# A change to a kernel

A Trainium2 kernel in raw Bass. Each change is traced through the code before it is run; then its result is given, and at the end why.

## The inputs

From the reference program:

~~~python
D_MODEL = 2048
BATCH = 1
SEQ = 1024
DEPTH = 1
DEC_BATCH = 8
DEC_SEQ = 8
PAST_LEN = 1024
PAGE_SIZE = 128
HEAD_DIM = 128
DIL_PAIRS = ((128, 1), (512, 4), (2048, 16))
N_GROUPS_A = len(DIL_PAIRS)
HEADS_PER_GROUP_A = 4
N_QH_A = N_GROUPS_A * HEADS_PER_GROUP_A
N_KVH_A = HEADS_PER_GROUP_A
WIDTH_A = HEADS_PER_GROUP_A * HEAD_DIM
WINDOW_MAX = 2048
N_QH_B = 8
N_KVH_B = 2
WIDTH_B = N_QH_B * HEAD_DIM
N_IDX_HEADS = 4
IDX_DIM = 64
TOPK_MAX = 256
BLOCK = 128
ROPE_THETA = 10000.0
EPS = 1e-6
SPLIT_SIZES = (N_QH_A * HEAD_DIM, N_KVH_A * HEAD_DIM, N_KVH_A * HEAD_DIM, WIDTH_A,
               N_QH_B * HEAD_DIM, N_KVH_B * HEAD_DIM, N_KVH_B * HEAD_DIM, WIDTH_B,
               N_IDX_HEADS * IDX_DIM, IDX_DIM, N_IDX_HEADS, D_MODEL, D_MODEL)
D_IN = sum(SPLIT_SIZES)
kernel_name = 'hybrid_dilated_dsa_gated_decode_step'
_drawn_inputs = setup_inputs
def setup_inputs(seed: int = 0) -> dict:
    key = jax.random.key(seed)
    ks = jax.random.split(key, 20)
    n_pages = PAST_LEN // PAGE_SIZE
    n_pool = (5 * DEC_BATCH * n_pages + 3) // 4
    win_buf = min(WINDOW_MAX, PAST_LEN)
    def nrm(k, shape, s=1.0):
        return s * jax.random.normal(k, shape, jnp.float32)
    page_table = jax.random.permutation(ks[7], n_pool)[: DEC_BATCH * n_pages].reshape(DEC_BATCH, n_pages).astype(jnp.int32)
    return {
        'x_prompt': nrm(ks[0], (BATCH, SEQ, D_MODEL)),
        'x_sample': nrm(ks[1], (DEC_BATCH, DEC_SEQ, D_MODEL)),
        'cache_win_k': nrm(ks[2], (DEPTH, DEC_BATCH, win_buf, N_KVH_A, HEAD_DIM)),
        'cache_win_v': nrm(ks[3], (DEPTH, DEC_BATCH, win_buf, N_KVH_A, HEAD_DIM)),
        'cache_k': nrm(ks[4], (DEPTH, n_pool, PAGE_SIZE, N_KVH_B, HEAD_DIM)),
        'cache_v': nrm(ks[5], (DEPTH, n_pool, PAGE_SIZE, N_KVH_B, HEAD_DIM)),
        'cache_idx_k': nrm(ks[6], (DEPTH, n_pool, PAGE_SIZE, IDX_DIM)),
        'page_table': page_table,
        'c_prompt': nrm(ks[8], (BATCH, D_MODEL)),
        'c_sample': nrm(ks[9], (DEC_BATCH, D_MODEL)),
        'g_norm': 1.0 + nrm(ks[10], (DEPTH, D_MODEL), 0.02),
        'w_ada': nrm(ks[11], (DEPTH, D_MODEL, 3 * D_MODEL), D_MODEL ** -0.5),
        'b_ada': nrm(ks[12], (DEPTH, 3 * D_MODEL), 0.02),
        'w_in': nrm(ks[13], (DEPTH, D_MODEL, D_IN), D_MODEL ** -0.5),
        'w_pa': nrm(ks[14], (DEPTH, WIDTH_A, D_MODEL), WIDTH_A ** -0.5),
        'w_pb': nrm(ks[15], (DEPTH, WIDTH_B, D_MODEL), WIDTH_B ** -0.5),
        'w_out': nrm(ks[16], (DEPTH, D_MODEL, D_MODEL), D_MODEL ** -0.5),
        'g_final': 1.0 + nrm(ks[17], (D_MODEL,), 0.02),
    }
def setup_inputs(seed=0):
    import zlib
    import numpy as np
    out = dict(_drawn_inputs(seed))
    spreads = {}
    factors = {'g_norm': 3.166, 'g_final': 2.826}
    for name, (base, spread) in spreads.items():
        noise = np.random.default_rng([zlib.crc32(name.encode()), seed]).standard_normal(out[name].shape)
        drawn = base * np.exp(spread * noise) if base else spread * noise
        out[name] = __import__('jax').numpy.asarray(drawn.astype(out[name].dtype))
    for name, factor in factors.items():
        out[name] = (out[name] * factor).astype(out[name].dtype)
    return out
~~~

## The kernel

This version passes the check below. Parts that the changes do not touch are left out, as marked.

~~~python
from contextlib import ExitStack
import numpy as np
import concourse.bass as bass
from concourse import mybir
F32 = mybir.dt.float32
F32R = mybir.dt.float32r
BF16 = mybir.dt.bfloat16
I32 = mybir.dt.int32
ALU = mybir.AluOpType
ACT = mybir.ActivationFunctionType
AX = mybir.AxisListType.X
P = 128
# ... lines 13 to 21 left out
PAGES = PAST // P
POOL_PAGES = 80
HD = 128
HA, HB, KVB, GRP = 4, 8, 2, 3
# ... lines 26 to 100 left out
def decode_step(nc, ins, outs, scr):
    ctx = ExitStack()
    with ctx:
# ... lines 104 to 108 left out
        banks = ctx.enter_context(nc.psum_tensor("banks", [P, 8, 512], F32))
# ... lines 110 to 318 left out
        def leave_act(act, t, par, earlier, func, b0=0):
# ... lines 320 to 324 left out
        def leave_rotated(dve, t, par, earlier, rotated, half, rows=P, plain=0, between=None, b0=0):
# ... lines 326 to 883 left out
        TA = NKA // P
# ... lines 885 to 919 left out
        k_landed = [sem(f"k_landed{i}") for i in range(2)]
# ... lines 921 to 923 left out
        st_done = sem("st_done")
        kp_act = sem("kp_act")
        kp_dve = sem("kp_dve")
# ... lines 927 to 947 left out
        RAW = 16 * (5 + PAGES)
        KU = 10
        KA_U = HA * TA // 4
        KEY_BANK = (6, 7, 4, 5, 6, 7, 6, 7, 0, 1)
        BY_ACT, BY_DVE = (0, 1, 4, 6, 7), (2, 3, 5, 8, 9)
        KC = KU // 2
# ... lines 954 to 975 left out
        def load_keys(sp, b, par):
            used = b >= 2
            load_rows(sp, b, par, (win_k, "cache_win_k"), (pool_k, "cache_k"), k_landed,
                      b * KU - 2 * KU + KA_U if used else 0, b * KU - KU if used else 0)
# ... lines 980 to 1041 left out
        def act_sample(act):
            def keys_out(s, groups):
                for j in groups:
                    act.wait_ge(st_done, s * KU + (j + 1))
                    nc.scalar.copy(kp_t[:, j * 512:(j + 1) * 512], banks[:, KEY_BANK[j], :]).then_inc(kp_act, 1)
# ... lines 1047 to 1069 left out
            for h in range(HA):
                nc.vector.tensor_copy(o_s[:, h, bass.ds(b * NT, NT)],
                                      banks[:, bank, h * (32 + NT):h * (32 + NT) + NT])
            nc.vector.tensor_copy(o_s[:, HA:, bass.ds(b * NT, NT)],
                                  banks[:, bank, P:P + SMP].rearrange("p (m n) -> p m n", n=NT)).then_inc(os_out, 1)
        def rows_out(dve, b):
            dve.wait_ge(ra_set, b + 1)
            dve.wait_ge(pva_done, b + 1)
            nc.vector.tensor_scalar(oa_row[:], banks[:, 1, 0:HD], row_s[:, RA:RA + 1], None, ALU.mult)\
                .then_inc(o_row_set, 1)
            dve.wait_ge(rb_set, b + 1)
            dve.wait_ge(so_done, b + 1)
            nc.vector.tensor_scalar(ob_row[:], banks[0:SMP, 3, 0:HD], row_s[0:SMP, RB:RB + 1], None, ALU.mult)\
                .then_inc(o_row_set, 1)
        def dve_sample(dve):
            def keys_out(s, groups):
                for j in groups:
                    dve.wait_ge(st_done, s * KU + (j + 1))
                    nc.vector.tensor_copy(kp_t[:, j * 512:(j + 1) * 512], banks[:, KEY_BANK[j], :]).then_inc(kp_dve, 1)
            nc.vector.memset(mx_col[:], 0.0).then_inc(mx_cleared, 1)
            keys_out(0, BY_DVE)
            dve.wait_ge(mx_cleared, 1)
            def body(b, par, half, last):
                col1 = lambda c, r0=0, r1=96: row_s[r0:r1, c:c + 1]
                def link(ins_, sem_, per, k):
                    ins_.then_inc(sem_, 1)
                    dve.wait_ge(sem_, b * per + k)
                dve.wait_ge(sa_done, b + 1)
                link(nc.vector.tensor_reduce(mx_col[:, 0:1], flat(0, P, NKA + SMP), AX, ALU.max), sa_step, 4, 1)
                link(nc.vector.transpose(mx_row[:], mx_col[:]), sa_step, 4, 2)
                link(nc.vector.tensor_reduce(mx_top[:], mx_row[:, 0:GRP * NT].rearrange("p (g t) -> p t g", g=GRP),
                                             AX, ALU.max), sa_step, 4, 3)
                link(nc.vector.tensor_scalar(nm_row[:].rearrange("p (g t) -> p g t", t=NT),
                                             mx_top[:, None, :].to_broadcast([P, 4, NT]), -SCALE, None, ALU.mult),
                     sa_step, 4, 4)
                if not isinstance(b, int) or b >= 1:
                    dve.wait_ge(ea_done, b)
                nc.vector.transpose(nm_col[:], nm_row[:]).then_inc(nma_set, 1)
                if not last:
                    keys_out(b + 1, BY_DVE[0:3])
                if not isinstance(b, int) or b >= 1:
                    outputs_out(dve, b - 1, 2)
                dve.wait_ge(sb_done, b + 1)
                link(nc.vector.tensor_reduce(col1(MXB, 0, SMP), flat(3, SMP, NK), AX, ALU.max), sb_step, 1, 1)
                nc.vector.tensor_scalar(col1(NMB, 0, SMP), col1(MXB, 0, SMP), -SCALE, None, ALU.mult)\
                    .then_inc(nmb_set, 1)
                if not last:
                    keys_out(b + 1, BY_DVE[3:])
                dve.wait_ge(eb_done, b + 1)
                nc.vector.reciprocal(col1(RB, 0, SMP), col1(LB, 0, SMP)).then_inc(rb_set, 1)
                dve.wait_ge(pa_turned, b + 1)
                nc.vector.tensor_copy(pa_t[:, 0:TA, :], banks[:, 6, 0:TA * 32].rearrange("p (c r) -> p c r", c=TA))
                nc.vector.tensor_copy(pa_t[0:SMP, TA, :], banks[0:SMP, 6, TA * 32:(TA + 1) * 32]).then_inc(pa_out, 1)
                dve.wait_ge(la_sum, b + 1)
                nc.vector.reciprocal(col1(RA, 0, P), banks[:, 2, 256:257]).then_inc(ra_set, 1)
                if last:
                    lower_o(dve, 0, 0)
                else:
                    rows_out(dve, b)
            each_sequence(dve, body)
            dve_merge(dve)
        def pe_sample(pe):
            def turn_keys(s, par, groups):
                for j in groups:
                    if j == 4:
                        pe.wait_ge(kp_act, s * KC + 1)
                    if j == 5:
                        pe.wait_ge(kp_act, s * KC + 2)
                    if j == 6:
                        pe.wait_ge(kp_act, s * KC + 3)
                    if j == 7:
                        pe.wait_ge(kp_dve, s * KC + 3)
                    for q in range(4):
                        x = 4 * j + q
                        if x < HA * TA:
                            src = win_k[par][:, x % TA, x // TA * HD:(x // TA + 1) * HD]
                        else:
                            y = x - HA * TA
                            src = pool_k[par][:, y % PAGES, y // PAGES * HD:(y // PAGES + 1) * HD]
                        tr = nc.tensor.transpose(banks[:, KEY_BANK[j], q * P:(q + 1) * P], src, ident[:])
# ... lines 1150 to 1158 stand in the diff
            def strips():
                return (0, 512, 0), (512, 1024, 1), (1024, NK, 2)
# ... lines 1161 to 1168 stand in the diff
                        pe.wait_ge(o_row_set, b * 2 - 1)
                    for h in range(HA):
                        keys = kp_t[:, h * NKA + a:h * NKA + z] if a < NKA else k_s[:, h, :]
                        nc.tensor.matmul(banks[32 * h:32 * h + 32, bank, c0:c0 + z - a], qa_own[:, par, h, :], keys,
                                         start=(c0 == 0), stop=False, skip_group_check=True)
                for a, z, bank in ((0, 512, 0), (512, NKA, 1), (NKA, NKA + SMP, 1)):
                    c0 = a - 512 * bank
                    mask = mask_sb[:, a:z] if a < NKA else maskn[:, par, :]
                    mm = nc.tensor.matmul(banks[:, bank, c0:c0 + z - a], identb[:], mask, start=False, stop=True,
                                          skip_group_check=True)
                mm.then_inc(sa_done, 1)
# ... lines 1180 to 1185 stand in the diff
                for a, z, bank in strips():
                    if bank and not last:
                        pe.wait_ge(kp_dve, b * KC + (KC + bank))
                    for kv in range(KVB):
                        keys = (kp_t[:, KB0 + kv * PAST + a:KB0 + kv * PAST + z] if a < PAST
                                else k_s[:, HA + kv, :])
                        nc.tensor.matmul(banks[32 * kv:32 * kv + 32, 3 + bank, 0:z - a],
                                         qb_own[:, par, 4 * kv:4 * kv + 4, :].rearrange("p h t -> p (h t)"), keys,
                                         start=True, stop=False, skip_group_check=True)
                for a, z, bank in strips():
                    mm = nc.tensor.matmul(banks[0:SMP, 3 + bank, 0:z - a], rep_own[:, par, :], keep_sb[:, a:z],
                                          start=False, stop=True, skip_group_check=True)
                mm.then_inc(sb_done, 1)
                pe.wait_ge(ea_done, b + 1)
                if not last:
                    turn_keys(b + 1, 1 - par, range(KA_U, KU))
                    pe.wait_ge(kp_act, b * KC + (KC + 4))
                for c in range(TA + 1):
                    n = min(P, NKA + SMP - c * P)
                    tr = nc.tensor.matmul(banks[0:n, 6, c * 32:(c + 1) * 32], pa_s[:, c * P:c * P + n], same[:, 0:32],
                                          start=True, stop=True)
                tr.then_inc(pa_turned, 1)
                pe.wait_ge(eb_done, b + 1)
                if not first:
                    pe.wait_ge(os_out, b)
                nc.tensor.matmul(banks[:, 2, 256:257], same[:], row_s[:, LA:LA + 1], start=True, stop=True)\
                    .then_inc(la_sum, 1)
                for c in range(PAGES):
                    nc.tensor.transpose(banks[:, 7, c * SMP:(c + 1) * SMP], pb_s[:, c * P:(c + 1) * P],
                                        ident[0:SMP, 0:SMP])
                nc.tensor.transpose(banks[0:SMP, 4, 0:SMP], pb_s[:, PAST:NK], ident[0:SMP, 0:SMP])\
                    .then_inc(pb_turned, 1)
                if isinstance(b, int) and b in (0, NB - 1):
                    pe.wait_ge(v_raw_landed[par], RAW)
                else:
                    pe.wait_ge(v_next_landed[par], (half + par) * RAW)
                pe.wait_ge(pa_out, b + 1)
                if not last:
                    pe.wait_ge(kp_dve, b * KC + 2 * KC)
                for c in range(TA + 1):
                    for h in range(HA):
                        v = win_v[par][:, c, h * HD:(h + 1) * HD] if c < TA else v_tok[0:SMP, QT, h * HD:(h + 1) * HD]
                        mm = nc.tensor.matmul(banks[32 * h:32 * h + 32, 1, 0:HD], pa_t[0:P if c < TA else SMP, c, :],
                                              v, start=(c == 0), stop=(c == TA), skip_group_check=True)
                mm.then_inc(pva_done, 1)
                pe.wait_ge(pb_out, b + 1)
                for c in range(PAGES + 1):
                    for kv in range(KVB):
                        c0 = (HA + kv) * HD
                        v = pool_v[par][:, c, kv * HD:(kv + 1) * HD] if c < PAGES else v_tok[0:SMP, QT, c0:c0 + HD]
                        w = pb_t[0:P if c < PAGES else SMP, c, kv * 32:(kv + 1) * 32]
                        mm = nc.tensor.matmul(banks[32 * kv:32 * kv + 32, 3, 0:HD], w, v, start=(c == 0),
                                              stop=(c == PAGES), skip_group_check=True)
                mm.then_inc(so_done, 1)
            each_sequence(pe, body)
            pe_merge(pe, turn_outputs)
        KA, KB_ = HA, HB
        KO = KA + KB_
        COLS = ((0, 3 * P), (3 * P, 6 * P), (6 * P, TOK))
        WN = [b - a for a, b in COLS]
        NP = [min(b, SEQ) - a for a, b in COLS]
        TILES = ((0, 1, 2), (3, 4, 5), (6, 7, 8))
        NCH = len(COLS)
        CW = 3 * P
        o_hi = at("o_hi", [P, KO, CW], F32R, A0)
        z_raw = at("z_raw", [P, KO, CW], F32, A0)
        o_lo = at("o_lo", [P, KO, CW], F32R, A0 + 18432)
        o_raw = at("o_raw", [P, KO, CW], F32, A0 + 18432)
        r_col = at("r_col", [P, 2, CW], F32, A0 + 36864)
        sq_out = at("sq_out", [P, 3, P], F32, A0 + 52224)
        sq_sum = at("sq_sum", [P, KT, 3], F32, A0 + 47744)
        g_row = [at(f"g_row{i}", [P, D // 2], F32, off) for i, off in enumerate((A0 + 40448, A0 + 48128))]
        m_hi = at("m_hi", [P, KT, CW], F32R, A0 + 70144)
        m_lo = at("m_lo", [P, KT, CW], F32R, A0 + 94720)
        m_raw = at("m_raw", [P, KT, CW], F32, A0 + 94720)
        y_row = at("y_row", [P, 3, D], F32, A0 + 119296)
        gates = at("gates", [P, 4, 2, CW], F32, A0 + 143872)
        u_raw = at("u_raw", [P, 4, KT, P], F32, A0 + 156160)
        u_hi = [at(f"u_hi{i}", [P, KT, P], F32R, off) for i, off in enumerate((A0 + 197120, A0 + 188928))]
        u_lo = [at(f"u_lo{i}", [P, KT, P], F32R, off) for i, off in enumerate((A0 + 53760, A0 + 61952))]
# ... lines 1266 to 2207 left out
~~~

## The check

Each version is built for the chip and then run in the instruction-level simulator with its race detector on. The run must end, and the outputs must be finite and agree with the reference within bounds. A version can fail by a data race, a semaphore race, a deadlock, NaN or inf, wrong values, a read of memory that it has not written, or a refusal by the build. The simulator fills memory that was never written with NaN and refuses most reads of bytes that still belong to an earlier tile.

## Change 1, to the kernel above

~~~diff
--- before.py
+++ after.py
@@ -1150,9 +1150,10 @@
                     tr.then_inc(st_done, 1)
             pe.wait_ge(end_dve, 3)
             pe.wait_ge(end_act, 3)
+            pe.wait_ge(k_landed[0], RAW)
+            turn_keys(0, 0, range(1))
             pe.wait_ge(ot_out, NJ // 3)
-            pe.wait_ge(k_landed[0], RAW)
-            turn_keys(0, 0, range(KU))
+            turn_keys(0, 0, range(1, KU))
             def turn_outputs(bank):
                 nc.tensor.transpose(banks[:, bank, 0:P], oa_row[:], ident[:])
                 nc.tensor.transpose(banks[:, bank, P:P + SMP], ob_row[:], ident[0:SMP, 0:SMP]).then_inc(so_turned, 1)
@@ -1161,8 +1162,8 @@
             def body(b, par, half, last):
                 pe.wait_ge(prep_set, 6 * b + 6)
                 first = isinstance(b, int) and b == 0
-                pe.wait_ge(kp_act, b * KC + KC)
-                pe.wait_ge(kp_dve, b * KC + KC)
+                pe.wait_ge(kp_act, b * KC + KA_U // 2)
+                pe.wait_ge(kp_dve, b * KC + KA_U // 2)
                 for a, z, bank in ((0, 512, 0), (512, NKA, 1), (NKA, NKA + SMP, 1)):
                     c0 = a - 512 * bank
                     if c0 == 0 and bank == 1 and not first:
@@ -1180,6 +1181,8 @@
                 if not first:
                     pe.wait_ge(o_row_set, b * 2)
                     turn_outputs(2)
+                pe.wait_ge(kp_act, b * KC + KC)
+                pe.wait_ge(kp_dve, b * KC + KC)
                 if not last:
                     pe.wait_ge(k_landed[1 - par], (half + (1 + par)) * RAW)
                     turn_keys(b + 1, 1 - par, range(0, KA_U))
~~~

### Trace

1. The diff, hunk by hunk.
   - Hunk 1: the wait on `k_landed[0]` moves ahead of the wait `ot_out >= NJ // 3`. Group 0 of `turn_keys` (bank 6, `st_done` value 1) now also runs before that wait. Groups 1 to 9 follow it.
   - Hunk 2: before the A scores (banks 0 and 1, `kp_t`), the waits on `kp_act` and `kp_dve` drop from `b * KC + KC` to `b * KC + KA_U // 2`.
   - Hunk 3: the two full waits reappear after the A scores and `turn_outputs(2)`, before the next sequence's keys are turned.

2. Constants. `KU = 10` gives 40 transposes. `HA * TA + KVB * PAGES` = 4·TA + 16, so TA = 6, `KA_U` = 6, NKA = 768, KC = 5 and `KA_U // 2` = 3. A keys fill `kp_t` columns 0 to 3071, which are groups 0 to 5. `BY_ACT` holds 0, 1, 4 of these and `BY_DVE` holds 2, 3, 5. Three copies on each engine therefore cover all A keys, so the count is right for the data the A scores read from `kp_t`.

3. Hunk 1: is group 0 early into an occupied bank 6? The waits `end_dve >= 3` and `end_act >= 3` stay ahead of it. What `ot_out` guards, and which banks the earlier phase leaves live, is in left-out lines. The transposes still issue in order 0 to 9, so `st_done` still reaches j+1 for group j, and `keys_out` matches. The source `win_k[0]` is guarded by `k_landed[0] >= RAW`, still ahead. Nothing printed speaks against this move; it stays undecided on the bank.

4. Hunk 2: do the removed counts protect anything besides `kp_t`? `KEY_BANK = (6, 7, 4, 5, 6, 7, 6, 7, 0, 1)`. Group 8 is turned into bank 0 and group 9 into bank 1, and both are in `BY_DVE`. Their evacuation is `nc.vector.tensor_copy(kp_t[...], banks[:, KEY_BANK[j], :]).then_inc(kp_dve, 1)`, the fourth and fifth increments. The A scores write `banks[32 * h:32 * h + 32, bank, ...]` with bank 0, then bank 1, and `start=(c0 == 0)`. The old wait for 5 made both copies finish first; the new wait for 3 does not.

5. First trip, b = 0. `turn_keys` at j = 6 waits `kp_act >= 3`, and at j = 7 waits `kp_dve >= 3`. Both new waits are thus already met when the body starts. The PE order is group 8 into bank 0 (`st_done` 9), group 9's four transposes into bank 1 (`st_done` 10), `prep_set >= 6`, then the first score matmul into bank 0. DVE begins reading bank 0 only after `st_done >= 9`, and bank 1 only after 10.

6. Could another wait order them? The condition `c0 == 0 and bank == 1 and not first` skips `o_row_set` at b = 0. `prep_set` is the only wait left. The printed DVE program, from `memset` through `keys_out(0, BY_DVE)` and the body, never increments `prep_set`. Its other producers are left out, but a printed link from `kp_dve` 4 or 5 to them does not exist. Hunk 3's full wait comes after the score matmuls. So the DVE reads of banks 0 and 1 and the PE writes there are unordered. The Trainium skill's PSUM page says that a TensorE write and a VectorE read on the same bank and quadrant at once raise a collision, with no arbitration.

7. Middle trip, b = 3: the previous body ran `pe.wait_ge(kp_dve, b * KC + 2 * KC)` with b = 2, that is 20 = 3·5 + 5, before its value matmuls. Groups 8 and 9 of sequence 3 are copied by then, so the weaker wait is harmless there. The last trip closes the same way through the body before it. Only the first sequence is exposed.

8. Hunk 3: deadlock? DVE completes `keys_out(0, BY_DVE)` before waiting on `sa_done`, so `kp_dve` reaches 5 without further help from PE. For ACT, groups 6 and 7 need only `st_done` 7 and 8, already issued. The B scores, reading groups 6 to 9, come after the full waits in PE program order. These close.

9. Weighing: the group 0 move cannot be settled from printed lines. The b = 0 overlap on banks 0 and 1 is concrete: the fourth and fifth `kp_dve` increments no longer precede the PE write, and the new `kp_act` and `kp_dve` waits are already satisfied. The forecast is a data race in PSUM at the first sequence, found by the detector before wrong pool keys could show in the outputs.

Verdict before the run: it fails with a data race (chance of passing: 5 in 100).

### Result

The version failed with a data race.

~~~text
PsumBankConflict: PSUM bank conflict (core 0): DVE READ(banks) and the earlier PE WRITE(banks) both use PSUM bank 0, partitions 0-31, and nothing orders them: the earlier instruction is PE instruction #13808 and engine DVE is only synchronized with PE instructions through #13803.
Prior Instruction I-15442 :  PE Matmult wait:S[kp_dve]>=3 out=[dt.float32@banks_set:[[4096, 32], [1, 512]]] in=[dt.float32@kp_t_138_set:[[5120, 128], [1, 512]], dt.float32@qa_own_156_set:[[256, 128], [1, 32]]] start_tensor_calc=True stop_tensor_calc=False tile_size=(128, 32) tile_position=(0, 0) 
Current Instruction I-9057 : DVE TensorCopy wait:S[st_done]>=9 out=[dt.float32@kp_t_138_set+4096:[[5120, 128], [1, 512]]] in=[dt.float32@banks_set:[[4096, 128], [1, 512]]]  update:S[kp_dve]++1
~~~

## Trying a fix

Steps 4 to 6 found this fault. I-15442 is the bank 0 score matmul, PE #13808, behind `kp_dve >= 3`; I-9057 is group 8's copy, synchronized through #13803. The repair needs the fifth `kp_dve` increment before the scores, which covers group 9 in bank 1 too.

~~~diff
--- before.py
+++ after.py
@@ -1164,5 +1164,5 @@
                 first = isinstance(b, int) and b == 0
                 pe.wait_ge(kp_act, b * KC + KA_U // 2)
-                pe.wait_ge(kp_dve, b * KC + KA_U // 2)
+                pe.wait_ge(kp_dve, b * KC + KC)
                 for a, z, bank in ((0, 512, 0), (512, NKA, 1), (NKA, NKA + SMP, 1)):
                     c0 = a - 512 * bank
~~~

With `kp_dve >= KC` at b = 0, both DVE copies end before the scores write banks 0 and 1. The lower `kp_act` count stays: groups 6 and 7 use banks 6 and 7, and at b = 0 hunk 3 waits for them before those banks or their keys are used. DVE reaches five without further PE work, so no deadlock arises. The early group 0 in bank 6 still rests on unprinted lines, though the run got past it. A pass is likely. Chance of passing: 90 in 100.

The patched version passed the check.

The pass confirms that the full `kp_dve` count before the scores closes the race; the patched version was not run on a chip. It cures the fault. Bank 0 alone needs the fourth increment, and bank 1 the fifth. The DVE half of the earlier start is given up, which leaves hunk 3's `kp_dve` wait redundant. The lowered `kp_act` count and the early group 0 passed together.

## Why change 1 failed

Two engines on one PSUM bank and quadrant need an order, by the message and the Trainium skill's PSUM page. Before the change the wait for `b * KC + KC` gave it, though it reads as a wait for the keys.

A run on a chip could go wrong if the accesses overlap: colliding reads mostly return wrong data. The matmul could also overwrite group 8's keys before they are copied.

The trace in hindsight. Steps 4 and 5 decided it, and both hold: the `KEY_BANK` lookup showed that the wait also protected banks 0 and 1, and the b = 0 trip showed the new wait already met.

Step 6 rested partly on the left-out producers of `prep_set`; the message settles that they give no ordering. Step 3 left the early group 0 in bank 6 open; the patched version keeps that move and passes the simulator, but the lines that would show what keeps bank 6 free are left out.

To carry over. When a semaphore wait is lowered to the count that the next instruction's input needs, check also which buffers, PSUM banks included, the dropped increments show as emptied, and whether that instruction or a later one ahead of the next full wait writes them with no other wait to order it, on every trip and on the first in particular.
